# A change to a kernel

A Trainium2 kernel in raw Bass. Each change is traced through the code before it is run; then its result is given, and at the end why.

## The inputs

From the reference program:

~~~python
D_MODEL = 2048
BATCH = 1
SEQ = 512
DEPTH = 1
N_META = 16
POOL_GROUPS = 4
POOL_WINDOWS = (2, 4, 8, 16)
POOL_WIDTH = D_MODEL // 2
POOL_GROUP_DIM = POOL_WIDTH // POOL_GROUPS
DN_HEADS = 16
DN_HEAD_DIM = 128
DN_WIDTH = DN_HEADS * DN_HEAD_DIM
CONV_WIDTH = 4
CHUNK = 64
NORM_EPS = 1e-6
IN_SPLIT_SIZES = (POOL_WIDTH, POOL_WIDTH, DN_WIDTH, DN_WIDTH, DN_WIDTH, DN_WIDTH, DN_HEADS, DN_HEADS, D_MODEL, D_MODEL)
IN_COLS = 2 * POOL_WIDTH + 4 * DN_WIDTH + 2 * DN_HEADS + 2 * D_MODEL
kernel_name = "hybrid_pool_gated_deltanet_block"
_drawn_inputs = setup_inputs
def setup_inputs(seed: int = 0) -> dict:
    key = jax.random.key(seed)
    ks = jax.random.split(key, 14)
    nrm = jax.random.normal
    x = nrm(ks[0], (BATCH, SEQ, D_MODEL), jnp.float32)
    meta_tokens = nrm(ks[1], (N_META, D_MODEL), jnp.float32)
    norm_w = 1.0 + 0.02 * nrm(ks[2], (DEPTH, D_MODEL), jnp.float32)
    w_in = nrm(ks[3], (DEPTH, D_MODEL, IN_COLS), jnp.float32) * D_MODEL ** -0.5
    conv_w = nrm(ks[4], (DEPTH, CONV_WIDTH, 3 * DN_WIDTH), jnp.float32) * CONV_WIDTH ** -0.5
    A_log = jnp.log(jax.random.uniform(ks[5], (DEPTH, DN_HEADS), jnp.float32, minval=1.0, maxval=16.0))
    dt = jnp.exp(jax.random.uniform(ks[6], (DEPTH, DN_HEADS), jnp.float32, minval=float(np.log(1e-3)), maxval=float(np.log(1e-1))))
    dt_bias = dt + jnp.log(-jnp.expm1(-dt))
    pool_mix = nrm(ks[7], (DEPTH, POOL_GROUPS, POOL_GROUP_DIM, POOL_GROUP_DIM), jnp.float32) * POOL_GROUP_DIM ** -0.5
    pool_scale = 1.0 + 0.02 * nrm(ks[8], (DEPTH, POOL_WIDTH), jnp.float32)
    dn_norm_w = 1.0 + 0.02 * nrm(ks[9], (DEPTH, DN_HEAD_DIM), jnp.float32)
    w_pool_out = nrm(ks[10], (DEPTH, POOL_WIDTH, D_MODEL), jnp.float32) * POOL_WIDTH ** -0.5
    w_dn_out = nrm(ks[11], (DEPTH, DN_WIDTH, D_MODEL), jnp.float32) * DN_WIDTH ** -0.5
    w_o = nrm(ks[12], (DEPTH, D_MODEL, D_MODEL), jnp.float32) * D_MODEL ** -0.5
    final_norm_w = 1.0 + 0.02 * nrm(ks[13], (D_MODEL,), jnp.float32)
    return {"x": x, "meta_tokens": meta_tokens, "norm_w": norm_w, "w_in": w_in, "conv_w": conv_w,
            "A_log": A_log, "dt_bias": dt_bias, "pool_mix": pool_mix, "pool_scale": pool_scale,
            "dn_norm_w": dn_norm_w, "w_pool_out": w_pool_out, "w_dn_out": w_dn_out, "w_o": w_o,
            "final_norm_w": final_norm_w}
def setup_inputs(seed=0):
    import zlib
    import numpy as np
    out = dict(_drawn_inputs(seed))
    spreads = {}
    factors = {'norm_w': 4.377, 'pool_scale': 8.0, 'dn_norm_w': 8.0, 'final_norm_w': 2.777}
    for name, (base, spread) in spreads.items():
        noise = np.random.default_rng([zlib.crc32(name.encode()), seed]).standard_normal(out[name].shape)
        drawn = base * np.exp(spread * noise) if base else spread * noise
        out[name] = jnp.asarray(drawn.astype(out[name].dtype))
    for name, factor in factors.items():
        out[name] = (out[name] * factor).astype(out[name].dtype)
    return out
~~~

## The kernel

This version passes the check below. Parts that the changes do not touch are left out, as marked.

~~~python
from contextlib import ExitStack
import concourse.bass as bass
from concourse import mybir
F32 = mybir.dt.float32
F32R = mybir.dt.float32r
ALU = mybir.AluOpType
ACT = mybir.ActivationFunctionType
AX_X = mybir.AxisListType.X
P = 128
D = 2048
SEQ = 512
META = 16
T = SEQ + META
HALF = SEQ // 2
MH = META // 2
TH = HALF + MH
KT = D // P
KH = KT // 2
PW = 1024
# ... lines 20 to 22 left out
HEADS = 16
# ... lines 24 to 26 left out
TAPS = 4
C = 128
NCH = SEQ // C
SLOTS = 2 * NCH
XC = SLOTS * C
XCM = XC + 2 * META
BS = 16
NB = C // BS
NBLK = SLOTS * NB + 2
BROW = BS * C + BS
# ... lines 37 to 45 left out
CB = 512
# ... lines 47 to 50 left out
ORDER_EARLY = (7, 6, 2, 5, 4, NEXT, 3)
EIGHT_FIRST = ("eight products, its own P1 first",)
EIGHT_SECOND = ("eight products, B22 first",)
EIGHT = ("eight products",)
# ... lines 55 to 61 stand in the diff
PIECES8 = {
    EIGHT_FIRST: ((1, 0), (1, 1), (2, 0), (2, 1), (7, 0), (7, 1), (4, 0), (4, 1), (NEXT, 0), (NEXT, 1)),
    EIGHT_SECOND: ((2, 0), (2, 1), (1, 0), (1, 1), (7, 0), (7, 1), (4, 0), (4, 1), (NEXT, 0), (NEXT, 1)),
    EIGHT: ((2, 0), (2, 1), (1, 0), (1, 1), (7, 0), (7, 1), (4, 0), (4, 1), (NEXT, 0), (NEXT, 1))}
FREED8 = {order: [1 + max(n for n, (at, xx, bank) in enumerate(CHUNKS8[order]) if at == piece) for piece in range(10)]
          for order in CHUNKS8}
SPLIT8 = {EIGHT_FIRST: {0: (4,), 7: (5,), 8: (6,), 9: (7,), 10: (8,), 11: (9,)},
          EIGHT_SECOND: {0: (3, 4), 3: (5,), 4: (6,), 5: (7,), 6: (8,), 8: (9,)},
          EIGHT: {0: (3, 4), 3: (5,), 4: (6,), 5: (7,), 6: (8,), 8: (9,)}}
NEXT8 = {EIGHT_FIRST: {12: 0, 14: 1, 16: 2}, EIGHT_SECOND: {10: 0, 12: 1, 14: 2}, EIGHT: {10: 0, 12: 1, 14: 2}}
AHEAD = 4
RINGS = 5
HK = KH // 2
# ... lines 75 to 88 left out
def eight(b):
    return order_of(b) in CHUNKS8
# ... lines 91 to 97 left out
        return sum(10 if eight(i) else chunks(i) for i in done)
    return sum({"sum": (4, 0), "add": (3, 3), "snap": (3, 2)}[what][eight(i)] for i in done)
def base_of(b):
    return counted(b, "chunk")
# ... lines 102 to 108 left out
    if eight(b) and product in (2, 7):
# ... lines 110 to 117 left out
CI = 0
CUP = CI + P
CEPS = CUP + C
CODD = CEPS + 1
NCONST = CODD + 1
CU, CONES = NCONST, NCONST + P
CSEL = CONES + P
CZERO = CSEL + P
NZERO = -(-NBLK * BROW // P)
NCOLS = CZERO + NZERO
NTILE_CONV = 3 * HEADS
ROW_NORM, ROW_PS, ROW_DN = 2 * NTILE_CONV, 2 * NTILE_CONV + KT, 2 * NTILE_CONV + KT + PW // P
NROW_A, NROW_B = ROW_DN + 1, 2 * NTILE_CONV
BETA, GCUM, NEG_EG, EG, EDEC, GL = range(6)
# ... lines 132 to 150 left out
def build(nc, x, meta_tokens, norm_w, w_in, conv_w, A_log, dt_bias, pool_mix, pool_scale, dn_norm_w,
# ... lines 152 to 157 left out
    inv_d = [nc.dram_tensor(f"inverse_scratch{i}", (P, NZERO), F32, kind="Internal").ap() for i in range(2)]
    outer = ExitStack()
    with outer:
        def tensors(stack):
            def sb(name, shape, dt=F32):
                return stack.enter_context(nc.sbuf_tensor(name, shape, dt))
            return sb
        def sem(name):
            return outer.enter_context(nc.semaphore(name))
        sb = tensors(outer)
        cst = sb("cst", [P, NCONST])
        vcol = sb("vcol", [P, NROW_A - ROW_NORM])
        convc = sb("convc", [P, TAPS, 3, HEADS])
        table = sb("table", [P, PAIRS, NKIND, NSLOT])
        ident = cst[:, CI:CI + P]
        eps = cst[:, CEPS:CEPS + 1]
# ... lines 174 to 177 left out
        XA = KH * TH
# ... lines 179 to 183 left out
        class Layout:
            def __init__(self):
                self.stack, self.at = ExitStack(), 0
            def tensor(self, name, shape, dt=F32):
                n = 1
                for k in shape:
                    n *= k
                self.at += -(-n // 8) * 8
                return self.stack.enter_context(nc.sbuf_tensor(name, [P] + list(shape), dt))
# ... lines 193 to 202 left out
        lay = layout(0)
# ... lines 204 to 225 left out
        xh, xl = {}, {}
# ... lines 227 to 229 left out
        xh[NEXT], xl[NEXT] = xh[1], xl[1]
# ... lines 231 to 233 left out
        snap = lay.tensor("snap", [4, TH])
# ... lines 235 to 247 left out
        lay = layout(1)
        f11 = lay.tensor("f11", [KH, TH])
        f21 = lay.tensor("f21", [KH, TH])
        f12 = lay.tensor("f12", [KH, TH])
        f22 = lay.tensor("f22", [KH, TH])
        fd = lay.tensor("fd", [KH, TH])
        prow = lay.tensor("prow", [2, P])
        al = lay.tensor("al", [2, HEADS])
# ... lines 256 to 262 stand in the diff
        for tile in range(1, 5):
            xt[tile] = lay.tensor(f"xt{tile}", [XA])[:, 0:D]
        lay.skip_to(X_AT + 10 * XA)
        xt[0] = lay.tensor("xt0", [XA])[:, 0:D]
        xsquare = lay.tensor("xsquare", [XA])[:, 0:D]
        lay.close()
        fs = [[f11, f12], [f21, f22]]
        lay = layout(2)
# ... lines 271 to 289 left out
        lay = layout(3)
# ... lines 291 to 313 left out
        lay = layout(4)
# ... lines 315 to 329 left out
        lay = layout(5)
# ... lines 331 to 348 left out
        pj = [outer.enter_context(nc.psum_tensor(f"pj{i}", [P, 2, 512], F32)) for i in range(2)]
        pg = [outer.enter_context(nc.psum_tensor(f"pg{i}", [P, 512], F32)) for i in range(3)]
        pt = outer.enter_context(nc.psum_tensor("pt", [P, 512], F32))
        banks = [pj[0][:, 0, :], pj[0][:, 1, :], pj[1][:, 0, :], pj[1][:, 1, :]]
        bank_a, bank_b, bank_c = banks[0:2], banks[2], banks[3]
        xbanks = [pg[0][:, :], pg[1][:, :], pg[2][:, :], bank_b]
        cbanks = [[bank[:, :] for bank in (pg[0], pg[1], pg[2], pt)], banks]
        cst_loaded, par_loaded, ba_loaded = sem("cst_loaded"), sem("par_loaded"), sem("ba_loaded")
        mix_loaded = sem("mix_loaded")
        xt_loaded = [sem(f"xt_loaded{i}") for i in range(5)]
        raw_loaded = [sem(f"raw_loaded{i}") for i in range(4)]
# ... lines 360 to 366 stand in the diff
        tab_act, tab_dve, tab_mid, tab_mm = sem("tab_act"), sem("tab_dve"), sem("tab_mid"), sem("tab_mm")
        zeroed = sem("zeroed")
        hi_done, lo_done, pe_chunk, sum_done = sem("hi_done"), sem("lo_done"), sem("pe_chunk"), sem("sum_done")
        snap_done, add_done, last_done = sem("snap_done"), sem("add_done"), sem("last_done")
# ... lines 371 to 386 left out
        blk_zeroed, w_prod, w_step = sem("blk_zeroed"), sem("w_prod"), sem("w_step")
# ... lines 388 to 429 left out
        TOK_COPIES = {m + (V0 <= m < Q0): m for m in TOK_STEPS}
# ... lines 431 to 441 left out
        def full_rows(scratch):
            rows = flat_rows(scratch)[0:SLOTS * NB * BROW].rearrange("(i r) -> i r", i=SLOTS)
            return rows[:, 0:C * C].rearrange("i (s c) -> s i c", c=C)
        def blocks(scratch, first, last):
            rows = flat_rows(scratch)[first * BROW:last * BROW].rearrange("(a r) -> a r", r=BROW)
# ... lines 447 to 456 left out
        def snapped(b, which):
            return counted(b, "snap") + {"s1": 1, "s4": 2, "s2": 3, "half": 2}[which]
# ... lines 459 to 464 left out
        def placed(kind, second, t):
            if kind in ("u", "k", "q", "v"):
                if not second:
                    return [(t[:, MH + c0_of(kind):META + HALF], slice(c0_of(kind), TH))]
                return ([(t[:, 0:MH], slice(0, MH))] if kind != "q" else []) + [(t[:, META + HALF:T], slice(MH, TH))]
            return [(t[:, HALF * second:HALF * (second + 1)], slice(MH, TH))]
# ... lines 471 to 497 left out
        def _(sp):
            sp.dma_start(cst[:, :], consts[:, 0:NCONST]).then_inc(cst_loaded, 16)
            for h in range(2):
                sp.dma_start(xt[0][h * MH:(h + 1) * MH, :], meta_tokens[(1 - h) * MH:(2 - h) * MH, :]).then_inc(xt_loaded[0], 16)
            def load_x(i):
                sp.dma_start(xt[i], x[0, (i - 1) * P:i * P, :]).then_inc(xt_loaded[i], 16)
            def load_raw(slot, quarter, col):
                r, c = KH * P * (quarter in (12, 22)), P * (quarter in (21, 22))
# ... lines 506 to 520 stand in the diff
            for slot, quarter in ((RA, 11), (RE, 12), (RB, 21), (RF, 22)):
                load_raw(slot, quarter, COL_U)
            sp.dma_start(wba[:, 0:KT, :], w_in[0, :, COL_BA:COL_GATE].rearrange("(k p) c -> p k c", p=P)).then_inc(ba_loaded, 16)
            sp.dma_start(sums[:, :, :], consts[:, CU:CU + 3 * P].rearrange("p (i c) -> p i c", i=3)).then_inc(ba_loaded, 16)
            sp.dma_start(al[:, 0, :], A_log.broadcast_to([P, HEADS])).then_inc(ba_loaded, 16)
            sp.dma_start(al[:, 1, :], dt_bias.broadcast_to([P, HEADS])).then_inc(ba_loaded, 16)
            def load_kq(d):
                for c in range(2):
                    sp.wait_ge(head_stored[c], 64 * d + 32)
                sp.wait_ge(pe_chunk, base_of(CP_PAIR0 + 4 * d + 3))
# ... lines 531 to 584 left out
            for i in range(4, NGATE):
# ... lines 586 to 589 left out
                if 6 <= i < 11:
                    part = slice(4 * (i - 6), 4 * (i - 5))
# ... lines 592 to 610 left out
            def load_c(u):
# ... lines 612 to 617 left out
                blk, part = u // 4, u % 4
# ... lines 619 to 636 left out
        def _(pe):
            def product(dst, lhs, rhs, start, stop):
                return pe.matmul(dst, lhs, rhs, start=start, stop=stop)
            def eight_products(b, par, kind, kind_next, hook):
# ... lines 641 to 646 left out
                for chunk, (at_split, factor, bank) in enumerate(plan):
                    c0 = c0_of(kind_next if factor == NEXT else kind)
                    if chunk == next(n for n in places["own"] if n > 1 or not is_first(b)):
                        pe.wait_ge(snap_done, snapped(b, "s1"))
                    if chunk == places["other"][0]:
                        need(pe, last_done, b)
                    if chunk == places["b"][0]:
                        need(pe, add_done, max(added(b - 1, "C11"), added(b - 1, "C21")) if b > 0 else 0)
                    if chunk == places["b"][2]:
                        pe.wait_ge(snap_done, snapped(b, "half"))
                    if chunk == ahead[0]:
# ... lines 658 to 667 stand in the diff
                        for w, xx, one, last in ((wh, xh, True, False), (wh, xl, False, False), (wl, xh, False, True)):
                            mm = pe.matmul(banks[bank][:, c0:TH], w[:, slot, k, :], xx[factor][:, kt, c0:TH],
                                           start=chunk in opened and one and k == 0,
                                           stop=chunk in closed and last and k == HK - 1, skip_group_check=True)
                        if k == HK - 1:
                            mm.then_inc(pe_chunk, 1)
                        if k % 2 == 1:
                            hook(2 * chunk + k // 2)
            def block_products(b, par, kind, kind_next, hook):
                if eight(b):
# ... lines 678 to 680 left out
                for i, what in enumerate(order):
                    if what == 7:
                        need(pe, add_done, added(b - 1, "C21"))
                    elif what == 6:
                        pe.wait_ge(snap_done, snapped(b, "s1"))
                    elif what == 4:
                        pe.wait_ge(snap_done, snapped(b, "s4"))
                    elif what == 2:
                        need(pe, add_done, added(b - 1, "C11"))
                    elif what == 5:
                        pe.wait_ge(snap_done, snapped(b, "s2"))
                    elif what == NEXT:
                        need(pe, last_done, b)
                    elif what == 3:
                        pe.wait_ge(add_done, added(b, "C22"))
                    c0 = c0_of(kind_next if what == NEXT else kind)
                    bank = bank_a[par] if what in (6, 5, 3) else bank_a[1 - par] if what == NEXT else bank_c if what == 2 else bank_b
                    opens, closes = what in (2, 7, NEXT), what in (3, 2, 4)
                    for h in range(2):
# ... lines 700 to 706 stand in the diff
                            for w, xx, one, last in ((wh, xh, True, False), (wh, xl, False, False), (wl, xh, False, True)):
                                mm = pe.matmul(bank[:, c0:TH], w[:, slot, k, :], xx[what][:, kt, c0:TH],
                                               start=opens and one and kt == 0, stop=closes and last and kt == KH - 1,
                                               skip_group_check=True)
                            if k == HK - 1:
                                mm.then_inc(pe_chunk, 1)
                            if k % 2 == 1:
                                hook(2 * chunk + k // 2)
            pe.wait_ge(cst_loaded, 16)
            pe.wait_ge(par_loaded, 16 * 7)
            pe.transpose(pt[:, 0:NROW_A], prow[0:NROW_A, 0, :], cst[0:NROW_A, CI:CI + NROW_A])
# ... lines 718 to 734 stand in the diff
            def table_steps(z, m):
                if (z, m) == (0, 7):
                    pe.wait_ge(ba_lo, 2)
                    pe.wait_ge(yp_done, 2 * TABLES_AT)
                    for xx, first in ((xh, True), (xl, False)):
                        for half, terms in ((0, ((0, 1), (KH, 2))), (1, ((0, 7), (2 * KH, 3)))):
                            for at, what in terms:
                                for kt in range(KH):
                                    mm = product(pg[half][:, 0:TH], wb[:, at + kt, :], xx[what][:, kt, :],
# ... lines 744 to 782 left out
            def delta(d, m):
# ... lines 784 to 787 left out
                if G0 <= m < G0 + 2:
# ... lines 789 to 795 left out
                    for n in range(NCH):
                        part = kq[:, 0, h, tokens(n)]
                        mm = product(pg[h][:, n * C:(n + 1) * C], part, part, True, True)
                    if h == 1:
                        for e in range(2):
                            part = kq[:, 0, e, 0:META]
# ... lines 802 to 811 left out
                if m in TOK_ROUNDS:
# ... lines 813 to 816 left out
                    for i, (what, at) in enumerate(TOK_ROUNDS[m]):
                        h, n = (at // NCH, at % NCH) if at < SLOTS else (at - SLOTS, None)
                        cols = slice(0, META) if n is None else tokens(n)
                        src = vch[:, h, cols] if what == "v" else kq[:, "kq".index(what), h, cols]
                        rows = slice(0, META) if n is None else slice(0, P)
# ... lines 822 to 946 left out
            def window_b(jp, c, u, first):
# ... lines 948 to 955 left out
                dst = pj[c][:, 0 if u == 0 else 1, :]
# ... lines 957 to 973 left out
            def tile_terms(blk, kt, n):
                own = slice(n * P, (n + 1) * P)
# ... lines 976 to 998 left out
        def _(act):
            def copy(dst, src):
                return act.activation(dst, src, ACT.Copy)
            def split_hi(of, par, at):
                what, half = piece(of, at)
                need(act, pe_chunk, ring_free(of, at))
                if half == 0:
                    if what in (1, 2, 4) or eight(of) and what == 7:
                        act.wait_ge(raw_loaded[buffer_of(of, par, what)], 16 * of + 16)
                    elif what == NEXT:
                        act.wait_ge(raw_loaded[RA], 16 * of + 32)
                    else:
                        act.wait_ge(sum_done, summed(of, {7: "S3", 6: "S2", 5: "S1", 3: "S4"}[what]))
                copy(wh[:, ring_slot(of, at), :, :], raw[:, buffer_of(of, par, what), HK * half:HK * (half + 1), :]).then_inc(hi_done, 1)
# ... lines 1013 to 1019 stand in the diff
                        act.wait_ge(pe_chunk, base_of(b) + t)
                        need(act, add_done, added(b - 1, "C22") if b > 0 else 0)
                        copy(snap[:, 3, c0:TH], bank_b[:, c0:TH]).then_inc(snap_done, 1)
# ... lines 1023 to 1028 left out
            def block_acts(b, par, kind, kind_next, event, hook):
                order, base = order_of(b), base_of(b)
                early = order.index(NEXT) < len(order) - 1 if NEXT in order else False
                for t in range(2 * len(order)):
                    c0 = c0_of(kind)
                    if t == 0 and order_of(b - 1) is not ORDER_EARLY:
                        act.wait_ge(pe_chunk, base)
                        act.wait_ge(add_done, added(b - 2, "C11"))
                        copy(snap[:, par, c0:TH], bank_a[par][:, c0:TH]).then_inc(snap_done, 1)
# ... lines 1038 to 1044 left out
                    if early and t == after(order, NEXT):
                        act.wait_ge(pe_chunk, base + t)
                        act.wait_ge(add_done, added(b - 1, "C11"))
                        copy(snap[:, 1 - par, c0_of(kind_next):TH], bank_a[1 - par][:, c0_of(kind_next):TH]).then_inc(snap_done, 1)
# ... lines 1049 to 1053 left out
            def last_to_time(b, par, kind, dst):
                act.wait_ge(pe_chunk, last_added(b))
                for part, cols in placed(kind, not eight(b), dst):
                    ins = copy(part, bank_a[par][:, cols])
                ins.then_inc(last_done, 1)
            def last_squashed(b, par, dst, function, made):
                half = HALF * (not eight(b))
                act.wait_ge(add_done, added(b, "C12" if eight(b) else "C11"))
                act.wait_ge(pe_chunk, last_added(b))
                act.activation(dst[:, half:half + HALF], bank_a[par][:, MH:TH], function).then_inc(last_done, 1)
                act.activation(dst[:, HALF - half:SEQ - half], dst[:, HALF - half:SEQ - half], function).then_inc(made, 1)
# ... lines 1065 to 1071 stand in the diff
                act.activation(xsquare[0:r, :], xt[i][0:r, :], ACT.Square, accum_out=stat[0:r, 0, i:i + 1]).then_inc(x_sq, 1)
                act.wait_ge(x_sq, i + 1)
                act.activation(stat[0:r, 1, i:i + 1], stat[0:r, 0, i:i + 1], ACT.Sqrt, bias=eps[0:r, :], scale=1.0 / D).then_inc(x_rms, 1)
# ... lines 1075 to 1080 stand in the diff
            for half in range(2):
                act.wait_ge(x_f, 8 + half)
                x_hi_part(2, half, f21)
            for at in range(2):
                split_hi(0, 0, at)
            for half in range(2):
                act.wait_ge(x_f, 16 + half)
# ... lines 1088 to 1096 stand in the diff
                    x_hi_part(7, t - 9, f12)
                if b == 1 and t in (1, 2):
                    act.wait_ge(x_sum, 5 + t - 1)
                    x_hi_part(6, t - 1, f11)
                if b == 1 and t in (5, 6):
                    act.wait_ge(x_sum, 7 + t - 5)
                    x_hi_part(4, t - 5, f21)
            def no_hook(h):
                return None
            def table_acts(z, m):
                if (z, m) == (0, 11):
                    act.activation(al[:, 0, :], al[:, 0, :], ACT.Exp).then_inc(tab_act, 1)
                if (z, m) == (0, 14):
# ... lines 1110 to 1112 left out
                    act.activation(tq[:, 2], tq[:, 1], ACT.Exp, scale=-1.0).then_inc(tab_act, 1)
# ... lines 1114 to 1123 left out
            def pool_blocks(g):
                for z in range(2):
                    b = 2 * g + z
                    def event(t, z=z, b=b):
# ... lines 1128 to 1134 stand in the diff
                        if b == 2 and t == 1:
                            second_squashed(1, szp[:, 1, :], ACT.Silu, zp_silu)
                        if z == 1 and t == 0 and g > 0:
# ... lines 1138 to 1143 left out
                    if eight(b):
# ... lines 1145 to 1149 left out
            def first_tap(p, k, c):
                b = pair_at(p, k)
                if c == 1:
                    act.wait_ge(add_done, added(b, "second"))
# ... lines 1154 to 1168 left out
            def delta(d, m):
# ... lines 1170 to 1174 left out
                if m in TOK_COPIES:
                    own = TOK_COPIES[m]
# ... lines 1177 to 1182 left out
                    for i, (what, at) in enumerate(TOK_ROUNDS[own]):
                        src = pt[:, i * P:(i + 1) * P]
                        if at >= SLOTS:
                            dst = kvm[0:META, 2 * "kv".index(what) + at - SLOTS, :]
                            scale = (cur[:, EDEC, at:at + 1] if what == "k" else rk[:, 0, at:at + 1])[0:META]
# ... lines 1188 to 1217 left out
                if m == L0 + 3:
# ... lines 1219 to 1222 left out
                    for first, second in PAIRED:
                        ins = act.activation(slots(st)[first, :, second], by_slot(pg[1], 2 * BS)[first], ACT.Copy, scale=-1.0)
# ... lines 1225 to 1234 left out
                if m == L0 + 3:
                    wait(m_tr, 1, 1)
                    wait(qd_ready, 1, 1)
                    for h in range(2):
                        act.activation(vnm[0:META, h, :], pt[0:META, h * HD:(h + 1) * HD], ACT.Copy,
                                       scale=qd[0:META, 1, SLOTS + h:SLOTS + h + 1]).then_inc(m_vn, 1)
                if R0 <= m < O0:
# ... lines 1242 to 1247 left out
                    if stage == 1:
                        wait(tr_mm, NCH, n + 1)
                        for h in range(2):
                            at = h * NCH + n
                            act.activation(vn[:, h, :], pg[0][:, 2 * HD + h * HD:2 * HD + (h + 1) * HD], ACT.Copy,
                                           scale=qd[:, 1, at:at + 1]).then_inc(vn_ready, 1)
# ... lines 1254 to 1465 left out
        def _(dve):
            tt = dve.tensor_tensor
            def split_lo(of, par, at):
                what, half = piece(of, at)
                slot = ring_slot(of, at)
                dve.wait_ge(hi_done, splits(of) + at + 1)
                tt(wl[:, slot, :, :], raw[:, buffer_of(of, par, what), HK * half:HK * (half + 1), :], wh[:, slot, :, :].bitcast(F32),
                   ALU.subtract).then_inc(lo_done, 1)
# ... lines 1474 to 1494 left out
            def c21(b, kind, dst):
# ... lines 1496 to 1498 left out
                for part, cols in placed(kind, 0, dst):
                    ins = tt(part, bank_b[:, cols], snap[:, 2, cols], ALU.subtract)
                ins.then_inc(add_done, 1)
            def c22(b, par, kind, dst):
                dve.wait_ge(snap_done, snapped(b, "s4"))
                dve.wait_ge(pe_chunk, base_of(b) + after(order_of(b), 5))
                for part, cols in placed(kind, 1, dst):
                    ins = tt(part, snap[:, 3, cols], bank_a[par][:, cols], ALU.subtract)
                ins.then_inc(add_done, 1)
            def c11(b, par, kind, dst):
                dve.wait_ge(snap_done, snapped(b, "s1"))
                dve.wait_ge(pe_chunk, base_of(b) + after(order_of(b), 2))
                for part, cols in placed(kind, 0, dst):
                    ins = tt(part, snap[:, par, cols], bank_c[:, cols], ALU.add)
                ins.then_inc(add_done, 1)
            def eight_steps(b, par, kind, dst, free, event, hook, early):
                def half_sum(one, two, second, where):
                    for part, cols in placed(kind, second, where):
                        ins = tt(part, one[:, cols], two[:, cols], ALU.add)
                    ins.then_inc(add_done, 1)
# ... lines 1519 to 1524 stand in the diff
                        s3(b + 1, 1 - par)
                    if t == 13 and not eight(b + 1):
                        s2(b + 1, 1 - par)
                    if t == 8 + late:
                        free(0)
# ... lines 1530 to 1545 stand in the diff
                        hook(2 * t + 1)
            def block_steps(b, par, kind, dst, free, event, hook, early=None):
                order = order_of(b)
                last = NEXT not in order
                seven_next = not last and not eight(b + 1)
                for t in range(2 * len(order)):
                    if t == 8:
                        free(1)
                        c22(b, par, kind, dst[1])
# ... lines 1555 to 1566 left out
                    if t == 10:
                        c21(b, kind, dst[1])
                    event(t)
                    if kind in ("u", "zp", "gate") and t == (13 if kind == "u" else 11 if last else 12):
                        free(0)
# ... lines 1572 to 1582 stand in the diff
                    if i == 0:
                        if b == 0:
                            dve.wait_ge(x_tr, 1)
                        k_half, half = b // 2, b % 2
                        src = xbanks[0][:, 0:KT * META].rearrange("p (k t) -> p k t", t=META)
                        ins = tt(fs[k_half][half][:, :, 0:MH], src[:, KH * k_half:KH * (k_half + 1), MH * half:MH * (half + 1)],
                                 bc(normw[:, KH * k_half:KH * (k_half + 1)], MH), ALU.mult)
                        if b == 3:
                            ins.then_inc(x_f, 1)
                    else:
                        dve.wait_ge(x_tr, n + 1)
                        at = MH + P * ((i - 1) % 2)
                        tt(fs[b // 2][(i - 1) // 2][:, 4 * (b % 2):4 * (b % 2) + 4, at:at + P],
                           xbanks[n % 4].rearrange("p (k t) -> p k t", k=4), bc(normw[:, 4 * b:4 * b + 4], P), ALU.mult).then_inc(x_f, 1)
            def x_total(dst, one, two, op, half):
                rows = slice(HK * half, HK * (half + 1))
                tt(dst[:, rows, :], one[:, rows, :], two[:, rows, :], op).then_inc(x_sum, 1)
            def x_lo_part(what, half, source, high):
                rows = slice(HK * half, HK * (half + 1))
                dve.wait_ge(x_hi, high)
# ... lines 1603 to 1626 stand in the diff
                if b == 0 and t in (5, 6):
                    dve.wait_ge(x_sum, 1 + t - 5)
                    x_total(f12, f12, f22, ALU.subtract, t - 5)
                if b == 0 and t in (12, 13):
                    x_lo_part(7, t - 12, f12, 9 + t - 12)
                if b == 0 and t in (15, 16):
                    dve.wait_ge(x_sum, 3 + t - 15)
                    dve.wait_ge(x_lo_pool, 1 + t - 15)
# ... lines 1635 to 1641 stand in the diff
                if b == 1 and t in (9, 10):
                    x_lo_part(4, t - 9, f21, 13 + t - 9)
            def ba_split():
# ... lines 1645 to 1654 left out
                for e in range(2):
                    src = wba[:, :, :].rearrange("p k (b h e) -> p k b h e", b=2, e=2)[:, :, :, :, e]
                    tt(parity(wb, e, 1), src, parity(wb, e, 0).bitcast(F32), ALU.subtract).then_inc(ba_lo, 1)
                dve.memset(tb[:, :, :, SLOTS:], 0.0).then_inc(ba_row, 1)
                dve.memset(tq[:, 5, :, SLOTS:], 0.0).then_inc(ba_row, 1)
            def table_dves(z, m):
# ... lines 1661 to 1665 left out
                if (z, m) == (0, 12):
                    dve.wait_ge(ba_tr, 1)
                    dve.wait_ge(ba_row, 2)
                    for e in range(2):
                        rows = slice(32 * e, 32 * e + 16)
# ... lines 1671 to 1673 left out
                        ins = dve.tensor_copy(tb[0:META, :, :, SLOTS + e].rearrange("p b a -> p (b a)"), src)
                    ins.then_inc(tab_dve, 1)
                    dve.wait_ge(tab_dve, 1)
                    for e in range(2):
                        dtb = al[:, 1, :].rearrange("p (h e) -> p h e", e=2)[:, :, e]
                        tt(tq[:, 0, :, NCH * e:NCH * (e + 1)], tb[:, 1, :, NCH * e:NCH * (e + 1)], bc(dtb, NCH), ALU.add)
                        ins = tt(tq[:, 0, :, SLOTS + e], tb[:, 1, :, SLOTS + e], dtb, ALU.add)
                    ins.then_inc(tab_dve, 1)
                if (z, m) == (1, 0):
# ... lines 1683 to 1686 left out
                    for e in range(2):
                        ea = al[:, 0, :].rearrange("p (h e) -> p h e", e=2)[:, :, e]
                        own = slice(NCH * e, NCH * (e + 1))
                        dve.scalar_tensor_tensor(tq[:, 5, :, own], tq[:, 4, :, own], -1.0, bc(ea, NCH), ALU.mult, ALU.mult)
                        ins = dve.scalar_tensor_tensor(tq[0:META, 5, :, SLOTS + e], tq[0:META, 4, :, SLOTS + e], -1.0, ea[0:META],
# ... lines 1692 to 1707 left out
            def pooling(g, c, n):
                levels = g + 1
                adds = g * (g + 1) + (1 - c) * levels + n
                source = ub[:, c, :] if n == 0 else pa[:, (n - 1) % 2, :]
# ... lines 1712 to 1735 left out
            for g in range(GROUPS):
                for z in range(2):
# ... lines 1738 to 1756 left out
                    def free(c, g=g, z=z):
                        if z == 1:
                            need(dve, yp_done, 2 * g)
                        elif g > 0:
                            dve.wait_ge(pool_step, 2 * g)
# ... lines 1762 to 1928 left out
                def free(c):
                    if b == CP_GATE0:
                        dve.wait_ge(head_stored[c], 16 * 4 * PAIRS)
                    else:
                        dve.wait_ge(gate_stored[c], 16 * (b - CP_GATE0))
# ... lines 1934 to 2012 left out
            def residual(blk, n):
# ... lines 2014 to 2018 left out
                part = res[:, n, blk * CB:(blk + 1) * CB]
                tt(part, part, cbanks[blk % 2][n], ALU.add).then_inc(res_done, 1)
            def weigh(blk, n):
                dve.wait_ge(c_ssq, 4 * blk + n + 1)
                dve.wait_ge(fnw_loaded, 16)
                cols = slice(blk * CB, (blk + 1) * CB)
# ... lines 2025 to 2035 left out
            for n in range(4):
# ... lines 2037 to 2043 left out
                dve.scalar_tensor_tensor(res[:, n, last], res[:, n, last], fin[:, 2, n:n + 1], fnw[:, last],
                                         ALU.mult, ALU.mult).then_inc(scaled_high, 1)
                dve.tensor_scalar(res[:, n, 1024:last.start], res[:, n, 1024:last.start], fin[:, 2, n:n + 1], None,
                                  ALU.mult).then_inc(scaled_high, 1)
        @block.gpsimd
        def _(pool):
            def mix_load(g):
                need(pool, mix_mm, g)
                pool.dma_start(mixcur[:, :, :], pool_mix[0, bass.ds(g, 1), :, :].rearrange("g (c p) d -> p (g c) d", p=P)
                               ).then_inc(mix_loaded, 16)
# ... lines 2054 to 2067 stand in the diff
                elif b < CP_PAIR0 - 1:
                    mix_load(b // 2 + 1)
                if b == 2 * TABLES_AT + 1:
                    pool.wait_ge(gsum_row, 1)
                    pool.dma_start(g_d[:, :, :], grow[0:PAIRS * NSLOT, :]).then_inc(gsum_stored, 16)
            def guard_load(d):
                need(pool, qkv_mm, NCH * d)
                guard = consts[:, CUP:CUP + C].unsqueeze(1).broadcast_to([P, SLOTS, C])
# ... lines 2076 to 2091 left out
            def inverses_back(d):
                pool.wait_ge(w_turned, d + 1)
                pool.wait_ge(blk_zeroed, 32)
                pool.dma_start(blocks(inv_d[1], 0, NBLK), wtr).then_inc(wtr_stored, 16)
                pool.dma_start(blocks(inv_d[0], 0, NBLK), wblk).then_inc(wblk_stored, 16)
                pool.wait_ge(wtr_stored, 16 * d + 16)
                pool.dma_start(slots(tm), full_rows(inv_d[1])).then_inc(tm_loaded, 16)
                pool.wait_ge(wblk_stored, 16 * d + 16)
                pool.wait_ge(tok_done, ALL_TOK * d + META_TOK)
                pool.dma_start(tail(st), blocks(inv_d[0], NBLK - 2, NBLK).rearrange("a j c -> j a c")).then_inc(st_loaded, 16)
                pool.dma_start(slots(st), full_rows(inv_d[0])).then_inc(st_loaded, 16)
            def head_out(d):
                pool.wait_ge(y_ready, 2 * d + 2)
                pool.dma_start(y_d[PW + CW * d:PW + CW * (d + 1), :].rearrange("(h e) t -> e h t", e=P), zst).then_inc(y_stored, 16)
            branch_store(GROUPS - 1)
# ... lines 2107 to 2114 stand in the diff
            row_addition(0)
            for d in range(PAIRS):
                blocks_out(d)
# ... lines 2118 to 2122 left out
            def gate_load(jp, c, first):
                if first:
                    pool.wait_ge(pe_chunk, ALL_CHUNKS)
# ... lines 2126 to 2149 left out
~~~

## The check

Each version is built for the chip and then run in the instruction-level simulator with its race detector on. The run must end, and the outputs must be finite and agree with the reference within bounds. A version can fail by a data race, a semaphore race, a deadlock, NaN or inf, wrong values, a read of memory that it has not written, or a refusal by the build. The simulator fills memory that was never written with NaN and refuses most reads of bytes that still belong to an earlier tile.

## Change 1, to the kernel above

~~~diff
--- before.py
+++ after.py
@@ -55,7 +55,7 @@
 REST = ((4, 1, "b"), (4, 5, "c"), (5, 1, "b"), (5, 5, "c"), (6, 3, "c"), (6, 2, "b"), (7, 3, "c"), (7, 2, "b"),
         (8, NEXT, "other"), (9, NEXT, "other"))
 CHUNKS8 = {
-    EIGHT_FIRST: ((0, 1, "own"), (1, 1, "own"), (2, 2, "own"), (3, 2, "own"), (2, 3, "other"), (3, 3, "other"),
+    EIGHT_FIRST: ((0, 1, "own"), (1, 1, "own"), (2, 3, "other"), (3, 3, "other"), (2, 2, "own"), (3, 2, "own"),
                   (0, 5, "other"), (1, 5, "other")) + REST,
     EIGHT_SECOND: ((0, 3, "other"), (1, 3, "other"), (0, 2, "own"), (1, 2, "own"), (2, 5, "other"), (3, 5, "other")) + REST,
     EIGHT: ((0, 2, "own"), (1, 2, "own"), (0, 3, "other"), (1, 3, "other"), (2, 5, "other"), (3, 5, "other")) + REST}
@@ -256,7 +256,6 @@
         wba = lay.tensor("wba", [3 * KH, 2 * HEADS])
         sums = lay.tensor("sums", [3, P])
         stat = lay.tensor("stat", [3, 5])
-        dg = lay.tensor("dg", [2, P])
         assert lay.at <= DW
         lay.skip_to(X_AT + 4 * XA)
         xt = [None] * 5
@@ -360,7 +359,7 @@
         rawb_loaded = [sem(f"rawb_loaded{i}") for i in range(3)]
         rawc_loaded = [sem(f"rawc_loaded{i}") for i in range(4)]
         par_tr, par_cols = sem("par_tr"), sem("par_cols")
-        x_sq, x_rms, x_rstd, x_scaled = sem("x_sq"), sem("x_rms"), sem("x_rstd"), sem("x_scaled")
+        x_sq, x_rms, x_rstd, x_scaled, x_scaled_last = sem("x_sq"), sem("x_rms"), sem("x_rstd"), sem("x_scaled"), sem("x_scaled_last")
         x_tr, x_f, x_hi, x_lo, x_lo_pool, x_sum = sem("x_tr"), sem("x_f"), sem("x_hi"), sem("x_lo"), sem("x_lo_pool"), sem("x_sum")
         ba_zero, ba_hi, ba_lo, ba_mm, ba_row = sem("ba_zero"), sem("ba_hi"), sem("ba_lo"), sem("ba_mm"), sem("ba_row")
         ba_tr, ba_sum = sem("ba_tr"), sem("ba_sum")
@@ -506,15 +505,6 @@
                 sp.dma_start(raw[:, slot, :, :], w_in[0, r:r + KH * P, bass.ds(col + c, P)].rearrange("(k p) c -> p k c", p=P)
                              ).then_inc(raw_loaded[slot], 16)
             load_x(1)
-            cv = conv_w[0].rearrange("t (n c) -> t n c", c=P)
-            n = NTILE_CONV
-            sp.dma_start(prow[0:n, 0, :], cv[0]).then_inc(par_loaded, 16)
-            sp.dma_start(prow[n:2 * n, 0, :], cv[1]).then_inc(par_loaded, 16)
-            sp.dma_start(prow[0:n, 1, :], cv[2]).then_inc(par_loaded, 16)
-            sp.dma_start(prow[n:2 * n, 1, :], cv[3]).then_inc(par_loaded, 16)
-            sp.dma_start(prow[ROW_NORM:ROW_PS, 0, :], norm_w[0].rearrange("(k p) -> k p", p=P)).then_inc(par_loaded, 16)
-            sp.dma_start(prow[ROW_PS:ROW_DN, 0, :], pool_scale[0].rearrange("(k p) -> k p", p=P)).then_inc(par_loaded, 16)
-            sp.dma_start(prow[ROW_DN:ROW_DN + 1, 0, :], dn_norm_w).then_inc(par_loaded, 16)
             load_x(2)
             load_x(3)
             load_x(4)
@@ -658,10 +648,10 @@
                         pe.wait_ge(add_done, added(b, "C12"))
                     half, slot = piece(b, at_split)[1], ring_slot(b, at_split)
                     if is_first(b) and chunk < 8:
-                        if factor == 1:
-                            pe.wait_ge(x_lo_pool, half + 1)
+                        if factor in (1, 2):
+                            pe.wait_ge(x_lo_pool, {1: 1, 2: 3}[factor] + half)
                         else:
-                            pe.wait_ge(x_lo, {2: 1, 3: 3, 5: 5}[factor] + half)
+                            pe.wait_ge(x_lo, {3: 1, 5: 3}[factor] + half)
                     pe.wait_ge(lo_done, splits(b) + at_split + 1)
                     for k in range(HK):
                         kt = HK * half + k
@@ -700,7 +690,7 @@
                         chunk = 2 * i + h
                         slot = ring_slot(b, chunk)
                         if b == 2 and what in (7, 6, 4):
-                            pe.wait_ge(x_lo, {7: 7, 6: 9, 4: 11}[what] + h)
+                            pe.wait_ge(x_lo, {7: 5, 6: 7, 4: 9}[what] + h)
                         pe.wait_ge(lo_done, splits(b) + chunk + 1)
                         for k in range(HK):
                             kt = HK * h + k
@@ -718,17 +708,20 @@
             pe.transpose(pt[:, 128:128 + NROW_B], prow[0:NROW_B, 1, :], cst[0:NROW_B, CI:CI + NROW_B]).then_inc(par_tr, 1)
             pe.wait_ge(x_scaled, 1)
             for kt in range(KT):
-                mm = product(xbanks[0][:, kt * META:(kt + 1) * META], xt[0][0:META, kt * P:(kt + 1) * P], dg[0:META, 0, 0:META], True, True)
+                mm = pe.transpose(xbanks[0][:, kt * META:(kt + 1) * META], xt[0][0:META, kt * P:(kt + 1) * P], cst[0:META, CI:CI + META])
             mm.then_inc(x_tr, 1)
             for i in range(1, 5):
-                pe.wait_ge(x_scaled, i + 1)
+                if i < 4:
+                    pe.wait_ge(x_scaled, i + 1)
+                else:
+                    pe.wait_ge(x_scaled_last, 1)
                 for b in range(4):
                     n = 1 + 4 * (i - 1) + b
                     if n >= 4:
                         pe.wait_ge(x_f, n - 3)
                     for k in range(4):
                         kt = 4 * b + k
-                        mm = product(xbanks[n % 4][:, k * P:(k + 1) * P], xt[i][:, kt * P:(kt + 1) * P], dg[:, i % 2, :], True, True)
+                        mm = pe.transpose(xbanks[n % 4][:, k * P:(k + 1) * P], xt[i][:, kt * P:(kt + 1) * P], ident)
                     mm.then_inc(x_tr, 1)
             def no_hook(h):
                 return None
@@ -1013,7 +1006,7 @@
             def eight_acts(b, par, kind, event, hook):
                 c0, late = c0_of(kind), chunks(b) - 16
                 for t in range(chunks(b)):
-                    if b == 0 and t == 2 or b > 0 and t == 0 and eight(b - 1):
+                    if b > 0 and t == 0 and eight(b - 1):
                         act.wait_ge(pe_chunk, base_of(b) + t)
                         copy(snap[:, par, c0:TH], bank_a[par][:, c0:TH]).then_inc(snap_done, 1)
                     if t == 9 + late:
@@ -1065,7 +1058,17 @@
             def second_squashed(b, dst, function, made):
                 act.wait_ge(add_done, added(b, "second"))
                 act.activation(dst[:, 0:SEQ], dst[:, 0:SEQ], function).then_inc(made, 1)
+            cv = conv_w[0].rearrange("t (n c) -> t n c", c=P)
+            n = NTILE_CONV
+            act.dma_start(prow[0:n, 0, :], cv[0]).then_inc(par_loaded, 16)
+            act.dma_start(prow[n:2 * n, 0, :], cv[1]).then_inc(par_loaded, 16)
+            act.dma_start(prow[0:n, 1, :], cv[2]).then_inc(par_loaded, 16)
+            act.dma_start(prow[n:2 * n, 1, :], cv[3]).then_inc(par_loaded, 16)
+            act.dma_start(prow[ROW_NORM:ROW_PS, 0, :], norm_w[0].rearrange("(k p) -> k p", p=P)).then_inc(par_loaded, 16)
+            act.dma_start(prow[ROW_PS:ROW_DN, 0, :], pool_scale[0].rearrange("(k p) -> k p", p=P)).then_inc(par_loaded, 16)
+            act.dma_start(prow[ROW_DN:ROW_DN + 1, 0, :], dn_norm_w).then_inc(par_loaded, 16)
             act.wait_ge(cst_loaded, 16)
+            act.activation(xsquare[:, 0:1], eps, ACT.Sqrt)
             for i in range(5):
                 r = TILE_ROWS[i]
                 act.wait_ge(xt_loaded[i], 32 if i == 0 else 16)
@@ -1075,6 +1078,8 @@
             def x_hi_part(what, half, source):
                 rows = slice(HK * half, HK * (half + 1))
                 copy(xh[what][:, rows, :], source[:, rows, :]).then_inc(x_hi, 1)
+            act.wait_ge(x_rstd, 5)
+            act.activation(xt[4], xt[4], ACT.Copy, scale=stat[:, 2, 4:5]).then_inc(x_scaled_last, 1)
             for half in range(2):
                 act.wait_ge(x_f, 6 + half)
                 x_hi_part(1, half, f11)
@@ -1088,9 +1093,12 @@
                 x_hi_part(3, half, f22)
             for at in range(2, 4):
                 split_hi(0, 0, at)
-            for half in range(2):
-                act.wait_ge(x_sum, 1 + half)
-                x_hi_part(5, half, fd)
+            act.wait_ge(x_sum, 1)
+            x_hi_part(5, 0, fd)
+            act.wait_ge(pe_chunk, 2)
+            copy(snap[:, 0, :], bank_a[0][:, 0:TH]).then_inc(snap_done, 1)
+            act.wait_ge(x_sum, 2)
+            x_hi_part(5, 1, fd)
             def x_his(b, t):
                 if b == 0 and t in (9, 10):
                     act.wait_ge(x_sum, 3 + t - 9)
@@ -1128,7 +1136,7 @@
                         if g == 0:
                             x_his(b, t)
                         if b == 0 and t == 8:
-                            act.wait_ge(x_lo, 6)
+                            act.wait_ge(x_lo, 4)
                             last_to_time(0, 0, "u", ub[:, 0, :])
                         if z == 0 and t == 0 and g > 0:
                             last_squashed(b - 1, 1, szp[:, 0, :], ACT.Silu, zp_silu)
@@ -1519,6 +1527,15 @@
                 late = chunks(b) - 16
                 for t in range(chunks(b)):
                     early(t)
+                    if t == 14 + late:
+                        free(1)
+                        dve.wait_ge(snap_done, snapped(b, "half"))
+                        dve.wait_ge(pe_chunk, base_of(b) + 13 + late)
+                        half_sum(snap[:, 3], bank_c, 1, dst[1])
+                        dve.wait_ge(pe_chunk, base_of(b) + 14 + late)
+                        for part, cols in placed(kind, 0, dst[1]):
+                            ins = dve.tensor_copy(part, bank_b[:, cols])
+                        ins.then_inc(add_done, 1)
                     for of, par_of, at in split_targets(b, par, t):
                         split_lo(of, par_of, at)
                     if t == 9 and not eight(b + 1):
@@ -1530,16 +1547,6 @@
                         dve.wait_ge(snap_done, snapped(b, "s1"))
                         dve.wait_ge(pe_chunk, base_of(b) + 6 + late)
                         half_sum(snap[:, par], bank_a[1 - par], 1, dst[0])
-                    if t == 14 + late:
-                        free(1)
-                        dve.wait_ge(snap_done, snapped(b, "half"))
-                        dve.wait_ge(pe_chunk, base_of(b) + 13 + late)
-                        half_sum(snap[:, 3], bank_c, 1, dst[1])
-                    if t == 15 + late:
-                        dve.wait_ge(pe_chunk, base_of(b) + 14 + late)
-                        for part, cols in placed(kind, 0, dst[1]):
-                            ins = dve.tensor_copy(part, bank_b[:, cols])
-                        ins.then_inc(add_done, 1)
                     event(t)
                     if t < 14:
                         hook(2 * t)
@@ -1572,11 +1579,6 @@
                         c11(b, par, kind, dst[0])
                     hook(2 * t)
                     hook(2 * t + 1)
-            dve.wait_ge(par_tr, 1)
-            dve.tensor_copy(convc[:, 0:2, :, :].rearrange("p a b c -> p (a b c)"), pt[:, 0:2 * NTILE_CONV]).then_inc(par_cols, 1)
-            dve.tensor_copy(vcol[:, :], pt[:, ROW_NORM:NROW_A]).then_inc(par_cols, 1)
-            dve.tensor_copy(convc[:, 2:4, :, :].rearrange("p a b c -> p (a b c)"), pt[:, 128:128 + NROW_B]).then_inc(par_cols, 1)
-            dve.wait_ge(par_cols, 3)
             def x_f_part(i):
                 for b in range(4):
                     n = 0 if i == 0 else 1 + 4 * (i - 1) + b
@@ -1603,24 +1605,32 @@
                 tt(xl[what][:, rows, :], source[:, rows, :], xh[what][:, rows, :].bitcast(F32), ALU.subtract).then_inc(x_lo, 1)
             for i in range(5):
                 r = TILE_ROWS[i]
+                if i == 4:
+                    x_f_part(2)
                 dve.wait_ge(x_rms, i + 1)
                 dve.reciprocal(stat[0:r, 2, i:i + 1], stat[0:r, 1, i:i + 1]).then_inc(x_rstd, 1)
-                dve.wait_ge(x_rstd, i + 1)
-                dve.tensor_scalar(dg[0:r, i % 2, 0:r], cst[0:r, CI:CI + r], stat[0:r, 2, i:i + 1], None, ALU.mult).then_inc(x_scaled, 1)
-                if i >= 1:
+                if i < 4:
+                    dve.wait_ge(x_rstd, i + 1)
+                    dve.tensor_scalar(xt[i][0:r, :], xt[i][0:r, :], stat[0:r, 2, i:i + 1], None, ALU.mult).then_inc(x_scaled, 1)
+                if i == 1:
+                    dve.wait_ge(par_tr, 1)
+                    dve.tensor_copy(convc[:, 0:2, :, :].rearrange("p a b c -> p (a b c)"), pt[:, 0:2 * NTILE_CONV]).then_inc(par_cols, 1)
+                    dve.tensor_copy(vcol[:, :], pt[:, ROW_NORM:NROW_A]).then_inc(par_cols, 1)
+                    dve.tensor_copy(convc[:, 2:4, :, :].rearrange("p a b c -> p (a b c)"), pt[:, 128:128 + NROW_B]).then_inc(par_cols, 1)
+                    dve.wait_ge(par_cols, 3)
+                if 1 <= i < 3:
                     x_f_part(i - 1)
-            for half in range(2):
-                dve.wait_ge(x_f, 8 + half)
-                x_lo_part(2, half, f21, 3 + half)
-            x_f_part(4)
+            for i in range(3, 5):
+                x_f_part(i)
             dve.wait_ge(x_f, 17)
             split_lo(0, 0, 0)
             split_lo(0, 0, 1)
-            for half in range(2):
-                x_total(fd, f12, f11, ALU.subtract, half)
-                split_lo(0, 0, 2 + half)
-            for half in range(2):
-                x_lo_part(3, half, f22, 5 + half)
+            x_total(fd, f12, f11, ALU.subtract, 0)
+            split_lo(0, 0, 2)
+            x_lo_part(3, 0, f22, 5)
+            split_lo(0, 0, 3)
+            x_lo_part(3, 1, f22, 6)
+            x_total(fd, f12, f11, ALU.subtract, 1)
             for half in range(2):
                 x_lo_part(5, half, fd, 7 + half)
             def x_sums(b, t):
@@ -1635,7 +1645,7 @@
                     x_total(f11, f12, f11, ALU.subtract, t - 15)
                 if b == 1 and t in (2, 3):
                     dve.wait_ge(x_sum, 5 + t - 2)
-                    dve.wait_ge(x_lo, 1 + t - 2)
+                    dve.wait_ge(x_lo_pool, 3 + t - 2)
                     x_total(f21, f11, f21, ALU.add, t - 2)
                 if b == 1 and t in (5, 6):
                     x_lo_part(6, t - 5, f11, 11 + t - 5)
@@ -2054,14 +2064,18 @@
             def branch_store(g):
                 pool.wait_ge(yp_done, 2 * g + 2)
                 pool.dma_start(y_d[bass.ds(g * GD, GD), :].rearrange("(c p) t -> p c t", p=P), yps[:, :, :]).then_inc(yp_stored, 16)
-            for half in range(2):
-                rows = slice(HK * half, HK * (half + 1))
-                pool.wait_ge(x_hi, half + 1)
-                pool.tensor_tensor(xl[1][:, rows, :], f11[:, rows, :], xh[1][:, rows, :].bitcast(F32), ALU.subtract).then_inc(x_lo_pool, 1)
+            for n, (what, source) in enumerate(((1, f11), (2, f21))):
+                for half in range(2):
+                    rows = slice(HK * half, HK * (half + 1))
+                    pool.wait_ge(x_hi, 2 * n + half + 1)
+                    pool.tensor_tensor(xl[what][:, rows, :], source[:, rows, :], xh[what][:, rows, :].bitcast(F32),
+                                       ALU.subtract).then_inc(x_lo_pool, 1)
             pool.wait_ge(x_sum, 6)
             mix_load(0)
-            pool.wait_ge(x_lo, 12)
+            pool.wait_ge(x_lo, 10)
             pool.memset(wb[:, :, :].bitcast(F32), 0.0).then_inc(ba_zero, 1)
+            for i in range(2):
+                pool.dma_start(inv_d[i], consts[:, CZERO:NCOLS]).then_inc(blk_zeroed, 16)
             for b in range(1, CP_PAIR0):
                 if b % 2 == 0:
                     branch_store(b // 2 - 1)
@@ -2107,8 +2121,6 @@
             pool.wait_ge(yp_stored, 16 * GROUPS)
             pool.memset(xin[:, 0:TAPS - 1], 0.0).then_inc(zeroed, 1)
             pool.memset(norms[:, :, :], 1.0).then_inc(zeroed, 1)
-            for i in range(2):
-                pool.dma_start(inv_d[i], consts[:, CZERO:NCOLS]).then_inc(blk_zeroed, 16)
             pool.wait_ge(gsum_stored, 16)
             pool.wait_ge(tab_dve, 6)
             guard_load(0)
~~~

### Trace

1. Hunks in order.
- `CHUNKS8[EIGHT_FIRST]`: chunks 2,3 (factor 3, "other") swap with 4,5 (factor 2, "own"); feeds `FREED8`, `pe_chunk` meanings.
- `dg` removed from layout 1; new semaphore `x_scaled_last`.
- Seven `prow` DMAs (`par_loaded`) move from SP to ACT.
- PE waits: factor 2 now on `x_lo_pool`; `x_lo` thresholds lowered by 2.
- PE `product` with `dg` becomes `pe.transpose` with the identity into `xbanks`; tile 4 waits `x_scaled_last`.
- ACT: block-0 `snap` copy leaves `eight_acts`, goes before `x_hi_part(5, 1)`; dummy Sqrt into `xsquare[:, 0:1]`; `xt[4]` scaled in place; `x_lo` 6→4.
- DVE: steps `14 + late` and `15 + late` merged, moved ahead of `split_lo`; `par_tr` copies moved to i == 1; `xt[0..3]` scaled in place; prologue reordered.
- Pool: `xl[2]` computed there; `x_lo` 12→10; `inv_d` zero DMAs moved earlier.

2. Recounts. `x_lo` now counts factor 3 (1,2), 5 (3,4), 7 (5,6), 6 (7,8), 4 (9,10), matching `{3: 1, 5: 3}`, `{7: 5, 6: 7, 4: 9}`, ACT's 4 and Pool's 10. `x_lo_pool` counts factor 1 (1,2) and factor 2 (3,4), matching `{1: 1, 2: 3}` and `3 + t - 2`, which keeps the `f21` overwrite behind Pool's read. `x_hi` order stays 1,1,2,2,3,3,5,5, so Pool's waits 1..4 and DVE's 5..8 name the right copies. `x_f` still runs 1 (meta), 2–5, 6–9, 10–13, 14–17. All counts agree.

3. Prologue progress. ACT runs Square and Sqrt for i = 0..4 on load waits only. DVE: scales tile 0, tile 1; waits `par_tr` (PE needs only `par_loaded` 112, issued at ACT's head); `x_f_part(0)`; scales tile 2; `x_f_part(1)`; scales tile 3; `x_f_part(2)`; reciprocal 4. ACT passes `x_rstd` 5 and raises `x_scaled_last`. PE n = 13 needs that plus `x_f` 10, from `x_f_part(3)`, which needs `x_tr` 10 on `x_scaled` 4. No cycle. `normw` comes from `vcol`, and `dve.wait_ge(par_cols, 3)` precedes `x_f_part(0)`.

4. In-place scaling. The DVE write of `xt[i]` follows `x_rms` i+1, which follows `act.wait_ge(x_sq, i + 1)`, so the Square read is finished. For tile 4 ACT itself waited `x_sq` 5, and `x_rstd` 5 covers `stat[:, 2, 4]`. Source and destination coincide exactly, not partially. The fp32 transposes have shapes [16,128]→[128,16] with a 16×16 identity, and [128,128] with `ident`. Transposing pre-scaled rows equals multiplying by the diagonal. These close.

5. The dummy activation. `act.activation(xsquare[:, 0:1], eps, ACT.Sqrt)` writes column 0 on 128 partitions, with no `then_inc`. Its neighbours on ACT:
`act.wait_ge(xt_loaded[i], 32 if i == 0 else 16)`, then `act.activation(xsquare[0:r, :], xt[i][0:r, :], ACT.Square, ...)`.
For i = 0 the Square writes `xsquare[0:16, 0:2048]`, which holds column 0. Is anything between the two writes? The `xt_loaded[0]` wait is met by SP's DMAs and says nothing of the Sqrt. Consecutive Squares in the passing code are ordered, since `act.wait_ge(x_sq, i + 1)` sits between each pair; the dummy has no such line. The Trainium skill's page "PSUM — Partial Sum Buffer" calls the ScalarE queue strict FIFO, but also states that a completion signal comes only from an increment on the producing instruction. The Trainium skill's page "ScalarE: Activation LUTs" says back-to-back ACTIVATEs overlap by about 93 ns. For a same-engine write after write the Trainium skill does not say that the two land in order. The content is scratch and nothing printed reads it, so values are unaffected, but the pair of writes is unordered on every schedule, and it is the first compute on ACT. Finding: an unsynchronised write-after-write on `xsquare[0:16, 0]`.

6. The moved `snap` copy. It waits `pe_chunk` 2. Chunk 0 needs `lo_done` 1 and `x_lo_pool` 1; chunk 1 needs `lo_done` 2 and `x_lo_pool` 2; none of these needs anything that ACT issues after the wait. PE's next "own" chunk is now 4, guarded by `pe.wait_ge(snap_done, snapped(b, "s1"))`, so `bank_a[0]` is read with PE busy on "other" only. `snap[:, 0, :]` is full width; kind "u" in block 0 opened chunk 0 over `c0:TH`, and `c0_of` is left out. DVE `x_lo_part(5, 1)` needs `x_hi` 8, issued after the copy and `x_sum` 2; PE chunk 7 needs that `x_lo` 4. The chain is acyclic: chunks 2,3 need `x_lo` 1,2 and `lo_done` 3,4, issued earlier on DVE.

7. The swap and the rings. Pieces 2 and 3 are last used at chunks 4 and 5 both before and after, so `FREED8` gives 5 and 6 unchanged; pieces 0,1 give 7,8. The first "other" chunk moves from 4 to 2, still factor 3, so `opened` follows the plan if derived from it; those lines are left out. `last_to_time(0, ...)` at t = 8 follows chunk 5. No fault here.

8. The merged DVE step. For block 0, late = 2, t = 16: waits `snap_done` "half", `pe_chunk` 15, then 16. Chunks 14,15 use pieces 7 (`(7, 3, "c"), (7, 2, "b")`). By `SPLIT8`, pieces up to 9 are split by t = 11. The "half" copy is ACT's t = 11. For 16-chunk blocks, t = 14 waits base+14, pieces split by t = 8. The `NEXT8` splits at t = 16 or 14 now come after the waits, and they serve the next block only. PE at `ahead[0]` waits `added(b, "C12")`, from step `8 + late`. The `add_done` order C12, half sum, copy is unchanged. Closed by `dve.wait_ge(pe_chunk, base_of(b) + 14 + late)`.

9. Moved DMAs. `prow` loads on ACT are plain HWDGE copies, and `pe.wait_ge(par_loaded, 16 * 7)` waits for the full count. The `inv_d` zeroing reads DRAM `consts`, writes DRAM scratch, and `pool.wait_ge(blk_zeroed, 32)` covers both. Removing `dg` only shrinks the layout below `DW`, since `skip_to` fixes `xt`.

10. DVE reorder. `x_total(fd, ..., 1)` reads `f12`, `f11` after `x_f` 17; later overwrites of `f12` wait `x_sum` 1+half. `x_lo_part(5, half)` reads `fd` behind `x_hi` 7+half, itself behind `x_sum`. Ordered.

11. Weighing. Counts, deadlock chains, PSUM guards and values all close. The one access left without an ordering line is the dummy Sqrt against the first Square on `xsquare`, present on every schedule and met at the very start. The forecast is a data race report there; a pass follows only if the detector treats ScalarE's queue order as ordering two writes.

Verdict before the run: it fails with a data race (chance of passing: 42 in 100).

### Result

The version failed with a data race.

~~~text
RaceCondition: Single-core race (core 0)
WRITE(xsquare) without proper synchronization with prior op WRITE(xsquare) which is Activation instruction #8, but this WRITE is only synchronized with Activation instructions through #0.
Prior Instruction I-15395 : ACT Activation wait:S[cst_loaded]>=16 out=[dt.float32@xsquare_set:[[2112, 128], [1, 1]]] in=[dt.float32@cst_set+256:[[258, 128], [1, 1]], 0, 1, 0] func=ActivationFunctionType.Sqrt 
Current Instruction I-15397 : ACT Activation wait:S[xt_loaded0]>=32 out=[dt.float32@xsquare_set:[[2112, 16], [1, 2048]], dt.float32@stat_set:[[15, 16], [1, 1]]] in=[dt.float32@xt0_set:[[2112, 16], [1, 2048]], 0, 1, 0] func=ActivationFunctionType.Square  update:S[x_sq]++1
~~~

## Trying a fix

Step 5 found this fault. The current instruction I-15397 is the i = 0 Square; the prior I-15395, Activation #8, is the added Sqrt. The wait on `xt_loaded0` orders the Square only through Activation #0. The Sqrt needs its own increment and an ACT wait; `x_sq` can carry both without a new semaphore.

~~~diff
--- before.py
+++ after.py
@@ -1069,10 +1069,11 @@
             act.dma_start(prow[ROW_DN:ROW_DN + 1, 0, :], dn_norm_w).then_inc(par_loaded, 16)
             act.wait_ge(cst_loaded, 16)
-            act.activation(xsquare[:, 0:1], eps, ACT.Sqrt)
+            act.activation(xsquare[:, 0:1], eps, ACT.Sqrt).then_inc(x_sq, 1)
+            act.wait_ge(x_sq, 1)
             for i in range(5):
                 r = TILE_ROWS[i]
                 act.wait_ge(xt_loaded[i], 32 if i == 0 else 16)
                 act.activation(xsquare[0:r, :], xt[i][0:r, :], ACT.Square, accum_out=stat[0:r, 0, i:i + 1]).then_inc(x_sq, 1)
-                act.wait_ge(x_sq, i + 1)
+                act.wait_ge(x_sq, i + 2)
                 act.activation(stat[0:r, 1, i:i + 1], stat[0:r, 0, i:i + 1], ACT.Sqrt, bias=eps[0:r, :], scale=1.0 / D).then_inc(x_rms, 1)
             def x_hi_part(what, half, source):
~~~

The Sqrt raises `x_sq` to 1 and ACT waits for it before the first Square; Square i then raises it to i + 2, the shifted wait, so both `xsquare` writes and every `stat` read are ordered. No semaphore is added. A left-out wait on `x_sq` would be one count early, which is unlikely. The early stop may hide a second fault in the reordered prologue or the moved `snap` copy, but the recounts close, so a pass is more likely. Chance of passing: 80 in 100.

The patched version passed the check.

The run confirms that the Sqrt and the first Square are now ordered, and that the shifted waits keep `stat` correct; the patched version was not run on a chip. The patch cures the fault and keeps the whole change. That no left-out line waits on `x_sq` cannot be read off the printed code; the pass shows only that no such line made the check fail. No other printed place needs mending, and no hunk was tested alone.

## Why change 1 failed

The rule comes from the message: the detector wants two writes to the same bytes synchronized even when ScalarE makes both, by a wait or an explicit drain. The Squares of the passing kernel were protected by `act.wait_ge(x_sq, i + 1)` between each pair, and before the change no ACT write to `xsquare` stood ahead of the first one.

No printed line reads `xsquare`, so whichever write lands last changes no result; likely only the checker objects (chip not run).

The trace in hindsight. Step 5 decided it, and it holds in its overlap and in its reading of the `xt_loaded[0]` wait.

Three statements were false in detail, and none changed the verdict. Step 3 said that ACT runs its Squares and Sqrts on load waits only, but `act.wait_ge(x_sq, i + 1)` also stands in that loop; ACT's own Square meets it. Step 3 also said PE needs only `par_loaded` 112 before `par_tr`, but `pe.wait_ge(cst_loaded, 16)` also stands there; SP's first DMA meets it, so no cycle arises. Step 5 said the skill page allows a completion signal only from the producing instruction, but that page also accepts an increment on a drain instruction.

The doubt in step 11, whether queue order on ScalarE counts as ordering two writes, is settled for the detector: it does not. Steps 6 and 7 touched left-out lines (`c0_of`, `opened`) and said so; step 8 took `added(b, "C12")` to come from step `8 + late` without its definition printed. The patched version keeps those lines and passes in the simulator.

To carry over. When a change adds a throwaway ScalarE activation into a scratch buffer in raw Bass, check the next access to those bytes, on the same engine too: the race detector wants a wait or an explicit drain before it that covers the completion of the throwaway write. If an existing semaphore carries the added increment, every later wait that counts on it must rise by that increment.
